# A change to a kernel

A Trainium2 kernel in Tile. Each change is traced through the code before it is run; then its result is given, and at the end why.

## The inputs

From the reference program:

~~~python
D_MODEL = 1024
BATCH = 1
SEQ = 512
DEPTH = 2
GRID_W = 64
CTX_LEN = 256
N_MIXERS = 4
EPS = 1e-6
F32 = jnp.float32
ML_HEADS = 4
ML_DK = 256
ML_DV = 512
ML_QK = ML_HEADS * ML_DK
ML_INNER = ML_HEADS * ML_DV
ML_CHUNK = 64
ML_SPLITS = (ML_QK, 2 * ML_QK, 2 * ML_QK + ML_INNER, 2 * ML_QK + 2 * ML_INNER, 2 * ML_QK + 3 * ML_INNER)
ML_PROJ = 2 * ML_QK + 3 * ML_INNER + 4 * ML_HEADS
AT_HEADS = 16
AT_KV_HEADS = 4
AT_GROUP = AT_HEADS // AT_KV_HEADS
AT_HEAD_DIM = 64
AT_WINDOW = 128
AT_BLOCK = 128
AT_Q = AT_HEADS * AT_HEAD_DIM
AT_KV = AT_KV_HEADS * AT_HEAD_DIM
AT_SPLITS = (AT_Q, AT_Q + AT_KV, AT_Q + 2 * AT_KV)
AT_PROJ = 2 * AT_Q + 2 * AT_KV
ROPE_BASE = 10000.0
SC_WIDTH = D_MODEL
SC_KSIZE = 3
SC_PROJ = 4 * SC_WIDTH
HG_EXPAND = 128
HG_HEADS = D_MODEL // HG_EXPAND
HG_FDIM = HG_HEADS * HG_EXPAND
HG_IDIM = D_MODEL
HG_HEAD_I = HG_IDIM // HG_HEADS
HG_CHUNK = 64
HG_SPLITS = (HG_FDIM, 2 * HG_FDIM, 3 * HG_FDIM, 3 * HG_FDIM + HG_IDIM)
def setup_inputs(seed: int = 0) -> dict:
    key = jax.random.key(seed)
    ks = iter(jax.random.split(key, 40))
    def nrm(shape, scale):
        return scale * jax.random.normal(next(ks), shape, F32)
    n_a, n_b, n_c, n_d = (_layers_of(m) for m in range(N_MIXERS))
    d = D_MODEL
    f_bias = jnp.linspace(3.0, 6.0, ML_HEADS, dtype=F32)
    ml_gate_b = jnp.stack([nrm((n_a, ML_HEADS), 0.1), f_bias + nrm((n_a, ML_HEADS), 0.1),
                           nrm((n_a, ML_HEADS), 0.1), f_bias + nrm((n_a, ML_HEADS), 0.1)], axis=1)
    return {
        'x': nrm((BATCH, SEQ, d), 1.0),
        'c': nrm((BATCH, d), 1.0),
        'ctx': nrm((BATCH, CTX_LEN, d), 1.0),
        'c_ctx': nrm((d,), 1.0),
        'ada_w': nrm((DEPTH, d, 3 * d), 0.5 * d ** -0.5),
        'ada_b': nrm((DEPTH, 3 * d), 0.02),
        'norm_g': 1.0 + nrm((DEPTH, d), 0.02),
        'ml_w_in': nrm((n_a, d, ML_PROJ), d ** -0.5),
        'ml_gate_b': ml_gate_b,
        'ml_head_g': 1.0 + nrm((n_a, ML_INNER), 0.02),
        'ml_w_out': nrm((n_a, ML_INNER, d), ML_INNER ** -0.5),
        'at_w_in': nrm((n_b, d, AT_PROJ), d ** -0.5),
        'at_q_g': 1.0 + nrm((n_b, AT_HEAD_DIM), 0.02),
        'at_k_g': 1.0 + nrm((n_b, AT_HEAD_DIM), 0.02),
        'at_sink': nrm((n_b, AT_HEADS), 1.0),
        'at_w_out': nrm((n_b, AT_Q, d), AT_Q ** -0.5),
        'sc_w_in': nrm((n_c, d, SC_PROJ), d ** -0.5),
        'sc_conv_w': nrm((n_c, SC_KSIZE, SC_WIDTH), SC_KSIZE ** -0.5),
        'sc_conv_b': nrm((n_c, SC_WIDTH), 0.02),
        'sc_w_out': nrm((n_c, SC_WIDTH, d), SC_WIDTH ** -0.5),
        'hg_w_in': nrm((n_d, d, HG_PROJ), d ** -0.5),
        'hg_f_b': nrm((n_d, 2, HG_FDIM), 0.1),
        'hg_lb': nrm((n_d, 2, DEPTH, HG_FDIM), 0.1),
        'hg_head_g': 1.0 + nrm((n_d, HG_IDIM), 0.02),
        'hg_w_out': nrm((n_d, HG_IDIM, d), HG_IDIM ** -0.5),
    }
def setup_inputs(seed=0):
    import zlib
    import numpy as np
    out = dict(_drawn_inputs(seed))
    spreads = {}
    factors = {'ada_b': 3.611,
     'norm_g': 8.0,
     'ml_head_g': 8.0,
     'at_q_g': 8.0,
     'at_k_g': 8.0,
     'at_sink': 8.0}
    for name, (base, spread) in spreads.items():
        noise = np.random.default_rng([zlib.crc32(name.encode()), seed]).standard_normal(out[name].shape)
        drawn = base * np.exp(spread * noise) if base else spread * noise
        out[name] = __import__('jax').numpy.asarray(drawn.astype(out[name].dtype))
    for name, factor in factors.items():
        out[name] = (out[name] * factor).astype(out[name].dtype)
    return out
~~~

## The kernel

This version passes the check below. Parts that the changes do not touch are left out, as marked.

~~~python
from contextlib import ExitStack
import concourse.bass as bass
import concourse.tile as tile
from concourse import mybir
from concourse.masks import make_identity
from concourse._compat import with_exitstack
F32 = mybir.dt.float32
F32R = mybir.dt.float32r
BF16 = mybir.dt.bfloat16
I32 = mybir.dt.int32
AF = mybir.ActivationFunctionType
ALU = mybir.AluOpType
AX = mybir.AxisListType
P = 128
D = 1024
KT = D // P
TL = 512
TC = 256
T = TL + TC
EPS = 1e-6
NH0 = 4
MAGIC = 196608.0
CLAMP = 30.0
NEG = -30000.0
BIG = -(2.0**100)
RS0 = 1.34 * 2.0**62
PASSES = ((0, 0), (0, 1), (1, 0))
@with_exitstack
def hybrid_kernel(ctx: ExitStack, tc: tile.TileContext, a: dict, out: bass.AP, dbg=None):
    nc = tc.nc
    ve, se, ge, te, sy = nc.vector, nc.scalar, nc.gpsimd, nc.tensor, nc.sync
    dbg = dbg or {}
    sb = ctx.enter_context(tc.tile_pool(name="sb", bufs=1))
    dr = ctx.enter_context(tc.tile_pool(name="dr", bufs=1, space=bass.MemoryType.DRAM))
    sb0 = tc.alloc_tile_pool(name="sb0", bufs=1, reuse_waits="tile")
    ps0 = tc.alloc_tile_pool(name="ps0", bufs=1, space=bass.MemoryType.PSUM, reuse_waits="tile")
    cnt = [0]
    def mk(pool, shape, dt, tag, bufs=1, name=None):
        cnt[0] += 1
        return pool.tile(shape, dt, tag=tag, bufs=bufs, name=f"{name or tag}{cnt[0]}")
    def t_(shape, dt, tag, bufs=1):
        return mk(sb, shape, dt, tag, bufs)
    def t0(shape, dt, tag, bufs=1):
        return mk(sb0, shape, dt, tag, bufs)
    def big(name):
        return mk(ps0, [P, 1024], F32, "big", 3, name)
    def ch(name):
        return mk(ps0, [P, 1024], F32, "ch", 1, name)
    def tmp(n=T, dt=F32):
        return t0([P, n], dt, "tmp", 5)
    def f32(ap):
        return ap.bitcast(F32)
    def copy(eng, dst, src):
        if eng is se:
            se.copy(dst, src)
        else:
            eng.tensor_copy(dst, src)
    def split(src, hi, lo, he=None, le=None):
        copy(he or se, hi, src)
        return (le or ve).tensor_sub(lo, src, f32(hi))
    def tri(dst, src, d, nb):
        sgn = 1 - 2 * d
        ge.affine_select(out=dst, in_=src, pattern=[[0, nb], [sgn, P]], compare_op=ALU.is_ge,
                         fill=NEG, base=0, channel_multiplier=-sgn)
# ... lines 65 to 72 left out
    def ada0(i):
        st = stage[i % 11]
        sy.dma_start(st, a["ada"][0, i // 2, :, 1 - i % 2])
        return st
# ... lines 77 to 81 left out
    def load_x():
        xs = [t_([P, 4, T], F32, n) for n in ("xa", "xb")]
        for j in range(KT):
            sy.dma_start(xs[j // 4][:, j % 4], a["xin"][:, j])
        return xs, [xs[j // 4][:, j % 4] for j in range(KT)]
# ... lines 87 to 109 left out
    modc = t_([P, 2, 3, KT, 2], F32, "modc")
    bp1 = t_([P, 2, KT], F32, "bp1")
    ve.tensor_scalar(bp1, adab[:, :, 1], 1.0, None, op0=ALU.add)
    def load_w(src, le=None, he=None, raw=None):
        if raw is None:
            raw = t_([P, 1024], F32, "wraw", 2)
        sy.dma_start(raw, src)
        hi = t_([P, 1024], F32R, "whi", 3)
        lo = t_([P, 1024], F32R, "wlo", 3)
        split(raw, hi, lo, he, le)
        return [w.rearrange("p (k c) -> p k c", k=4) for w in (hi, lo)]
    def load_unit(arr, le=None):
        return [load_w(arr[hf], le) for hf in range(2)]
    def after(*insts):
        st = ExitStack()
        for i in insts:
            st.enter_context(tc.issue_after(getattr(i, "ins", i)))
        return st
    def mm3(outs, w, ms, first, last):
        for i, (s, m) in enumerate(PASSES):
            for o, mv in zip(outs, ms):
                te.matmul(o, w[s], mv[m], start=first and i == 0, stop=last and i == 2)
    def rsqrt(dst, v, y, w, prev=None):
        if prev is not None:
            with after(prev):
                tbl = se.preload_act_table_set("natural_log_exp_and_others")
            with after(tbl):
                se.activation(y, v, AF.Ln)
        else:
            se.activation(y, v, AF.Ln)
        exp = se.activation(y, y, AF.Exp, scale=-0.5)
        ve.tensor_mul(w, y, y)
        ve.scalar_tensor_tensor(w, w, -0.5, v, ALU.mult, ALU.mult)
        return exp, ve.scalar_tensor_tensor(dst, w, 1.5, y, ALU.add, ALU.mult)
    def dots(layer, part, j, src, c2, vecs=(0, 1), pool=()):
        for v in vecs:
            if v in pool:
                ge.tensor_mul(src, src, c2[:, v])
                se.activation(src, src, AF.Copy, accum_out=modc[:, layer, part, j, v : v + 1])
                continue
            junk = t0([P, 1024], BF16, "junk", 1)
            ve.tensor_tensor_reduce(
                out=junk, in0=src, in1=c2[:, v], scale=1.0, scalar=0.0,
                op0=ALU.mult, op1=ALU.add, accum_out=modc[:, layer, part, j, v : v + 1])
    def mod_fix(layer, part, j, nv=2):
        m = modc[:, layer, part, j, 0:nv]
        if part == 1:
            ve.tensor_scalar(m, m, bp1[:, layer, j : j + 1], ng[:, layer, j : j + 1], op0=ALU.add, op1=ALU.mult)
        else:
            ve.tensor_scalar(m, m, adab[:, layer, part, j : j + 1], None, op0=ALU.add)
    HL = HC = None
    def hparts(k, lat=True, cx=True):
        r = []
        if lat:
            r.append((HL[:, 0, k], HL[:, 1, k]))
        if cx:
            r.append((HC[:, 0, k], HC[:, 1, k]))
        return r
# ... lines 168 to 186 left out
    HL = t_([P, 2, KT, TL], F32R, "HL")
    HC = t_([P, 2, KT, TC], F32R, "HC")
# ... lines 189 to 200 left out
    for j in range(KT):
# ... lines 202 to 211 left out
        mul = (ge if j else ve).tensor_mul(xr, x[j], rstd)
# ... lines 213 to 220 left out
        for u in range(2):
            w = wq[u][j // 4]
            for f in range(2):
                c = slice(f * P, (f + 1) * P)
                mm3([acc[u][:, f * TL : (f + 1) * TL]], (w[0][:, j % 4, c], w[1][:, j % 4, c]), hparts(j, cx=False), st, sp)
                for i, (wi, m) in enumerate(PASSES):
                    te.matmul(acc[2][:, u * TL + f * TC : u * TL + (f + 1) * TC], w[wi][:, j % 4, c], HC[:, m, j],
                              start=False, stop=sp and f == 1 and i == 2)
    qkp = t0([P, 6144], F32R, "qkp")
    qk = qkp.rearrange("p (m f t) -> p m f t", m=4, f=2)
    for u in range(2):
        for f in range(2):
            split(acc[2][:, u * TL + f * TC : u * TL + (f + 1) * TC], qk[:, 2 * u, f, TL:T], qk[:, 2 * u + 1, f, TL:T])
    for f in range(2):
        for u in range(2):
            evac = split(acc[u][:, f * TL : (f + 1) * TL], qk[:, 2 * u, f, 0:TL], qk[:, 2 * u + 1, f, 0:TL])
    negM_d = dr.tile([64, T], F32, name="negM_d")
    mexp_d = dr.tile([64, T], F32, name="mexp_d")
    gcol = t0([P, 6, 8], F32, "gcol")
    ebcol = t0([P, 6, 8], F32, "ebcol")
    def gates(pg):
# ... lines 242 to 245 left out
        se.activation(i_, pg[64:128, 0:T], AF.Identity, bias=gb[64:128])
        ve.tensor_scalar(t2, f, CLAMP, 0.0, op0=ALU.add, op1=ALU.min)
        ve.tensor_scalar(f, f, -CLAMP, None, op0=ALU.max)
        se.activation(f, f, AF.Exp, scale=-1.0)
        se.activation(f, f, AF.Ln, bias=1.0)
        ve.tensor_sub(f, t2, f)
        ve.tensor_scalar(t2, f, MAGIC, MAGIC, op0=ALU.add, op1=ALU.subtract)
        ve.tensor_sub(f, f, t2)
        def scan(dst, src, op):
            for r, (c0, l0) in ((slice(0, 32), (slice(TL, T), slice(0, TL))),
                                (slice(32, 64), (slice(T - 1, TL - 1, -1), slice(TL - 1, None, -1)))):
                ve.tensor_tensor_scan(dst[r, c0], src[r, c0], src[r, c0], 0.0, op0=op, op1=ALU.bypass)
                last = dst[r, T - 1 : T] if r.start == 0 else dst[r, TL : TL + 1]
                ve.tensor_tensor_scan(dst[r, l0], src[r, l0], src[r, l0], last, op0=op, op1=ALU.bypass)
        scan(t3, t2, ALU.add)
        scan(t2, f, ALU.add)
        fa, fb = t3, t2
        ve.tensor_scalar(f, i_, MAGIC, MAGIC, op0=ALU.add, op1=ALU.subtract)
        ve.tensor_sub(i_, i_, f)
        ve.tensor_sub(f, f, fa)
# ... lines 266 to 270 left out
        se.activation(fa, fa, AF.Exp, scale=-1.0)
        ve.tensor_scalar(t4, t4, -1.0, None, op0=ALU.mult)
        sy.dma_start(negM_d, t4)
        sy.dma_start(mexp_d, fa)
        for src, dst in ((f, gcol), (i_, ebcol)):
            pt = ch("pgt")
# ... lines 277 to 279 left out
            for d in range(2):
                gates.last = ve.tensor_copy(dst[:, :, 4 * d : 4 * d + 4], p3[:, :, 32 * d : 32 * d + 4])
    def proj_ft(unit, f, name):
        pb = big(name)
        for k in range(KT):
            hi, lo = unit[k // 4]
            c = slice(f * P, (f + 1) * P)
            mm3((pb[:, 0:TL], pb[:, TL:T]), (hi[:, k % 4, c], lo[:, k % 4, c]), hparts(k), k == 0, k == KT - 1)
        return pb
    def q_k(h):
        qkp = t0([P, 6144], F32R, "qkp")
        v = qkp.rearrange("p (m f t) -> p m f t", m=4, f=2)
        for u in range(2):
            unit = load_unit(a["w0"][h, u])
            for f in range(2):
                pb = proj_ft(unit, f, "pqk")
                split(pb[:, 0:T], v[:, 2 * u, f], v[:, 2 * u + 1, f])
        return qkp, v
    def scores(v):
        s = t0([P, 3584], F32, "s")
        for b in (4, 5, 0, 1, 2, 3):
            pb = big("psc")
            ks = slice(b * P, (b + 1) * P)
            for f in range(2):
                w = (v[:, 2, f, ks], v[:, 3, f, ks])
                lat, cx = [[(v[:, 0, f, l:r], v[:, 1, f, l:r])] for l, r in ((0, TL), (TL, T))]
                if b < 4:
                    mm3((pb[:, 0:TL],), w, lat, f == 0, f == 1)
                else:
                    mm3((pb[:, 0:TL], pb[:, TL:T]), w, lat + cx, f == 0, f == 1)
            o, n = (b * TL, TL) if b < 4 else (2048 + (b - 4) * T, T)
            scores.last = se.mul(s[:, o : o + n], pb[:, 0:n], 0.0625)
        return s
    def decay(h, s, qkp):
        nM, nD = [None, None], [None, None]
        pbt = t0([P, 1792], F32, "pb")
        S4, S5 = s[:, 2048 : 2048 + T], s[:, 2048 + T : 2048 + 2 * T]
        B4, B5 = pbt[:, 512:1152], pbt[:, 1152:1792]
        def col(t, b, d):
            return t[:, b, 4 * d + h : 4 * d + h + 1]
        def rows(d):
            nM[d] = t0([P, T], F32, f"bc{d}")
            sy.dma_start(nM[d], negM_d[32 * d + h : 32 * d + h + 1].partition_broadcast(P))
            sy.dma_start(rowt[32 * d : 32 * d + 1], mexp_d[32 * d + h : 32 * d + h + 1])
            nD[d] = tmp()
            tri(nD[d].rearrange("p (b t) -> p b t", t=P), nM[d].rearrange("p (b t) -> p b t", t=P), d, 6)
        def ebl(d, b, *ranges):
            e = tmp()
            l, r = b * P, (b + 1) * P
            se.activation(e[:, l:r], nD[d][:, l:r], AF.Exp, bias=col(gcol, b, d))
            for lo, hi in ranges:
                se.activation(e[:, lo:hi], nM[d][:, lo:hi], AF.Exp, bias=col(gcol, b, d))
            return e
        def mul(dst, e, d, b, s_ap):
            ve.scalar_tensor_tensor(dst, e, col(ebcol, b, d), s_ap, ALU.mult, ALU.mult)
        n = 0
        def den_split(acc):
            hl = [tmp(T, F32R), tmp(T, F32R)]
            split(acc, hl[0], hl[1])
            return hl
        def den_mm(d, hl):
            nonlocal n
            for i in range(2):
                for lo, hi in ((0, TL), (TL, T)):
                    te.matmul(pd[:, lo:hi], sel[d], hl[i][:, lo:hi], start=(n == 0), stop=(n == 3))
                n += 1
        rows(1)
        acc = tmp()
        e = ebl(1, 4, (0, TL))
        mul(B4, e[:, 0:640], 1, 4, S4[:, 0:640])
        e = ebl(1, 5, (0, 640))
        mul(B5[:, 0:TL], e[:, 0:TL], 1, 5, S5[:, 0:TL])
        mul(S5[:, TL:640], e[:, TL:640], 1, 5, S5[:, TL:640])
        mul(B5[:, TL:640], e[:, 640:T], 1, 5, S5[:, 640:T])
        ge.tensor_add(acc[:, 0:TL], B4[:, 0:TL], B5[:, 0:TL])
        ge.tensor_add(acc[:, TL:640], B4[:, TL:640], S5[:, TL:640])
        ge.tensor_copy(acc[:, 640:T], B5[:, TL:640])
        for b in range(4):
            sj = s[:, b * TL : (b + 1) * TL]
            l, r = b * P, (b + 1) * P
            e = ebl(1, b, *([(0, l)] if b else []))
            mul(pbt[:, l:r], e[:, l:r], 1, b, sj[:, l:r])
            if b:
                mul(sj[:, 0:l], e[:, 0:l], 1, b, sj[:, 0:l])
                ge.tensor_add(acc[:, 0:l], acc[:, 0:l], sj[:, 0:l])
        ge.tensor_add(acc[:, 0:TL], acc[:, 0:TL], pbt[:, 0:TL])
        hl = den_split(acc)
        yield
        pd = ch("pden")
        den_mm(1, hl)
        rows(0)
        acc = tmp()
        e = ebl(0, 4, (0, TL), (640, T))
        mul(S4, e, 0, 4, S4)
        e = ebl(0, 5, (0, TL))
        mul(S5[:, 0:TL], e[:, 0:TL], 0, 5, S5[:, 0:TL])
        mul(S5[:, 640:T], e[:, 640:T], 0, 5, S5[:, 640:T])
        ge.tensor_add(acc[:, 0:TL], S4[:, 0:TL], S5[:, 0:TL])
        ge.tensor_copy(acc[:, TL:640], S4[:, TL:640])
        ge.tensor_add(acc[:, 640:T], S4[:, 640:T], S5[:, 640:T])
        for b in range(4):
            sj = s[:, b * TL : (b + 1) * TL]
            l, r = b * P, (b + 1) * P
            e = ebl(0, b, *([(r, TL)] if b < 3 else []))
            mul(sj[:, l:TL], e[:, l:TL], 0, b, sj[:, l:TL])
            ge.tensor_add(acc[:, l:TL], acc[:, l:TL], sj[:, l:TL])
        hl = den_split(acc)
        yield
        den_mm(0, hl)
        den = tmp()[0:64]
# ... lines 390 to 418 left out
        for b in (4, 5, 0, 1, 2, 3):
            o, n = (b * TL, TL) if b < 4 else (2048 + (b - 4) * T, T)
            hi, lo = qkp[:, o : o + n], plo[b]
            split(s[:, o : o + n], hi, lo, se, ge if b in (4, 0, 2) else ve)
            pl[b] = (hi, lo)
        yield pl
    def v_proj(h, vv):
        for u in range(2):
            unit = load_unit(a["w0"][h, 2 + u], ge)
            for tp in range(3):
                pb = big("pv")
                pbv = pb.rearrange("p (b c) -> p b c", b=2)
                for b in range(2):
                    n = 2 * tp + b
                    for k in range(KT):
                        hk = [(HL[:, m, k, n * P : (n + 1) * P] if n < 4 else HC[:, m, k, (n - 4) * P : (n - 3) * P])
                              for m in range(2)]
                        w = unit[k // 4]
                        mm3((pbv[:, b, 0:256],), hk, [(w[0][:, k % 4], w[1][:, k % 4])], k == 0, k == KT - 1)
                split(pbv[:, :, 0:256], *[m[:, 2 * tp : 2 * tp + 2, u * 256 : (u + 1) * 256] for m in vv])
                yield
    def pv(vv, pl, s):
        H = s[:, 0 : 4 * T].rearrange("p (e t) -> p e t", e=4)
        ss = tmp()
        for e in range(4):
            pb = big("ppv")
            ec = slice(e * P, (e + 1) * P)
            for n, b in enumerate((4, 5, 0, 1, 2, 3)):
                hi, lo = pl[b]
                for i, (v, m) in enumerate(((0, hi), (0, lo), (1, hi))):
                    te.matmul(pb[:, 0:TL], vv[v][:, b, ec], m[:, 0:TL], start=(n == 0 and i == 0), stop=(n == 5 and i == 2))
                    if b >= 4:
                        te.matmul(pb[:, TL:T], vv[v][:, b, ec], m[:, TL:T], start=(n == 0 and i == 0), stop=(n == 1 and i == 2))
            se.copy(H[:, e], pb[:, 0:T])
            if e == 0:
# ... lines 454 to 458 left out
        hl = [tmp(T, F32R), tmp(T, F32R)]
        split(ss, hl[0], hl[1])
        pb = ch("pss")
        for i in range(2):
            for lo, hi in ((0, TL), (TL, T)):
                te.matmul(pb[:, lo:hi], onesr, hl[i][:, lo:hi], start=(i == 0), stop=(i == 1))
        v = tmp()
        ve.tensor_scalar(v, pb[:, 0:T], 1.0 / 512, EPS, op0=ALU.mult, op1=ALU.add)
        r = t0([P, T], F32, "bc0")
        rsqrt(r, v, tmp(), tmp(), lastsq)
        for e in range(4):
            (ge if e % 2 else ve).tensor_mul(H[:, e], H[:, e], r)
        return H
    def o_z(h, finish, pre=None):
        if h:
            so_t = t0([P, 1536], F32, "pb")
            so_t = [so_t[:, 0:T], so_t[:, T : 2 * T]]
        else:
            xb = t_([P, 4, T], F32, "xb")
            so_t = [xb[:, 0], xb[:, 1]]
        for half in range(2):
            uo = load_unit(a["w0"][h, 4 + 2 * half])
            so = []
            for f in range(2):
# ... lines 483 to 486 left out
                if pre:
                    pre(2 * half + f, t)
            yield
            uz = load_unit(a["w0"][h, 5 + 2 * half])
            for f in range(2):
                e = 2 * half + f
                pb = proj_ft(uz, f, "pz")
                t = tmp() if h else xb[:, 2 + f]
                for l, r in [(TL, T), (0, TL)] if h == 3 and e == 3 else [(0, T)]:
                    se.activation(t[:, l:r], pb[:, l:r], AF.Tanh, scale=0.5)
                    ve.scalar_tensor_tensor(t[:, l:r], t[:, l:r], 1.0, pb[:, l:r], ALU.add, ALU.mult)
                    finish(e, t, so[f], l, r)
            yield
    def w_out(h, g, parts, done=None, ws=None):
        for u in range(4):
            hi, lo = ws[u] if ws else load_w(a["wo0"][h, u], ge)
            for f in range(2):
                dt = 2 * u + f
                pb = big("pwo")
                c = slice(f * P, (f + 1) * P)
                for e in range(4):
                    mm3([pb[:, l:r] for _, l, r in parts], (hi[:, e, c], lo[:, e, c]),
                        [(g[0][:, e, l:r], g[1][:, e, l:r]) for _, l, r in parts], e == 0, e == 3)
                for v, l, r in parts:
                    ve.scalar_tensor_tensor(x[dt][:, l:r], pb[:, l:r], modc[:, 0, 2, dt, v : v + 1], x[dt][:, l:r],
                                            ALU.mult, ALU.add)
                if done:
                    done(dt)
            yield
    LAT, CTX = (0, 0, TL), (1, TL, T)
    def run(gen):
        for _ in gen:
            pass
    gates(pg)
    s = scores(qk)
    ve.tensor_scalar(hg, hg, 0.25, None, op0=ALU.mult)
    todo = [(0, 2, j, 2) for j in range(KT)] + [(1, p, j, 2 if p < 2 else 1) for p in range(3) for j in range(KT)]
    stage = [vga[:, 2048:3072], t0([P, 1024], F32, "qkt")]
    def mods(n):
        for _ in range(min(n, len(todo))):
            layer, part, j, nv = todo.pop(0)
            st = stage[len(todo) % 2]
            sy.dma_start(st, a["ada"][layer, j, :, part])
            dots(layer, part, j, st, c2, range(nv), pool=(1,) if len(todo) > 18 else ())
            mod_fix(layer, part, j, nv)
    xa = t_([P, 4, T], F32, "xa")
    def keep(e, t, so, l, r):
        ve.scalar_tensor_tensor(xa[:, e], so, 1.0, t, ALU.add, ALU.mult)
    dec = decay(0, s, qkp)
    oz = o_z(0, keep)
    next(dec)
    next(oz)
    with after(gates.last, scores.last):
        mods(4)
    next(oz)
    next(dec)
    mods(6)
    next(oz)
    next(oz)
    pl = next(dec)
    stage[1] = t0([P, 1024], F32, "pb")
    mods(4)
# ... lines 549 to 553 left out
    H = pv(vv, pl, s)
    g = [m.rearrange("p (e t) -> p e t", e=4) for m in (t0([P, 3072], F32R, "vga"), vgb)]
    for e in range(4):
        t = tmp()
        ve.scalar_tensor_tensor(t, xa[:, e], hg[:, e : e + 1], H[:, e], ALU.mult, ALU.mult)
        split(t, g[0][:, e], g[1][:, e])
    xs, x = load_x()
    for h in range(1, NH0):
        qkp, qk = q_k(h)
        wo = w_out(h - 1, g, (LAT, CTX))
        next(wo)
        s = scores(qk)
        dec = decay(h, s, qkp)
        next(dec)
        next(wo)
        next(wo)
        next(dec)
        next(wo)
        vgs = [t0([P, 3072], F32R, n) for n in ("vga", "vgb")]
        vv = [m.rearrange("p (t e) -> p t e", t=6) for m in vgs]
        vp = v_proj(h, vv)
        next(vp)
        pl = next(dec)
        run(vp)
        H = pv(vv, pl, s)
        g = [m.rearrange("p (e t) -> p e t", e=4) for m in vgs]
        def pre(e, so, H=H):
            ve.scalar_tensor_tensor(so, so, 1.0, H[:, e], ALU.add, ALU.mult)
        def gated(e, t, so, l, r, g=g, h=h):
            t = t[:, l:r]
            ve.scalar_tensor_tensor(t, t, hg[:, 4 * h + e : 4 * h + e + 1], so[:, l:r], ALU.mult, ALU.mult)
            split(t, g[0][:, e, l:r], g[1][:, e, l:r])
        run(o_z(h, gated, pre))
    def sums(part, ss):
        _, l, r = part
        def done(dt):
            if dt == 0:
                se.activation(ss, x[0][:, l:r], AF.Square)
            else:
                sq = tmp()[:, 0 : r - l]
                done.last = se.activation(sq, x[dt][:, l:r], AF.Square)
                ve.tensor_add(ss, ss, sq)
        return done
    def norm1(part, ss, h1, prev):
        v, l, r = part
        n = r - l
        pb = ch("pstat")[:, 0:n]
        te.matmul(pb, ones, ss, start=True, stop=True)
        w = tmp()[:, 0:n]
        ve.tensor_scalar(w, pb, 1.0 / D, EPS, op0=ALU.mult, op1=ALU.add)
        rsqrt(ss, w, tmp()[:, 0:n], tmp()[:, 0:n], prev)
        for j in range(KT):
            xr, hf = tmp()[:, 0:n], tmp()[:, 0:n]
            (ge if j % 3 else ve).tensor_mul(xr, x[j][:, l:r], ss)
            ve.tensor_scalar(hf, xr, modc[:, 1, 1, j, v : v + 1], modc[:, 1, 0, j, v : v + 1], op0=ALU.mult, op1=ALU.add)
            split(hf, h1[:, 0, j], h1[:, 1, j])
    ssc, ssl = t0([P, TC], F32, "bc0"), t0([P, TL], F32, "bc1")
    w3a, w3s = t0([P, 6, 4, 256], F32R, "qkp"), t0([P, 3584], F32R, "s")
    w3b = w3s[:, 0:2048].rearrange("p (m k c) -> p m k c", m=2, k=4)
    ws = []
    for u in range(4):
        hi, lo = (w3a[:, 2 * u], w3a[:, 2 * u + 1]) if u < 3 else (w3b[:, 0], w3b[:, 1])
        raw = t_([P, 1024], F32, "wraw", 2)
        sy.dma_start(raw, a["wo0"][3, u])
        split(raw.rearrange("p (k c) -> p k c", k=4), hi, lo)
        ws.append((hi, lo))
    kunit = load_unit(a["w1"][0])
    vunit = [load_w(a["w1"][1, 0])]
    pbt = t0([P, 1792], F32R, "pb")
    raw = t_([P, 1024], F32, "wraw", 2)
    sy.dma_start(raw, a["w1"][1, 1])
    vh = [pbt[:, 0:1024], w3s[:, 2048:3072]]
    split(raw, *vh)
    vunit.append([m.rearrange("p (k c) -> p k c", k=4) for m in vh])
    sums_c, sums_l = sums(CTX, ssc), sums(LAT, ssl)
    run(w_out(3, g, (CTX,), sums_c, ws))
    HC = t_([P, 2, KT, TC], F32R, "HC")
    norm1(CTX, ssc, HC, sums_c.last)
    run(w_out(3, g, (LAT,), sums_l, ws))
    HL = t_([P, 2, KT, TL], F32R, "HL")
    norm1(LAT, ssl, HL, sums_l.last)
    ps0.release()
    sb0.release()
    sb1 = tc.alloc_tile_pool(name="sb1", bufs=1, reuse_waits="tile")
    ps1 = tc.alloc_tile_pool(name="ps1", bufs=1, space=bass.MemoryType.PSUM, reuse_waits="tile")
    def t1(shape, dt, tag, bufs=1):
        return mk(sb1, shape, dt, tag, bufs)
    def tmp1():
        return t1([P, TL], F32, "tmp1", 4)
    def bank(name, tag="b1", bufs=2):
        return mk(ps1, [P, 512], F32, tag, bufs, name)
    sy.dma_start(xs[0][:, :, TL:T], a["cs"])
    cos, sin = xs[0][:, 0:2, TL:T], xs[0][:, 2:4, TL:T]
    def two(ap):
        return ap.rearrange("p (a b) -> p a b", a=2)
    gn = t1([P, 4], F32, "gn")
    sy.dma_start(gn, a["gn"])
    ve.tensor_scalar(gn[:, 0:2], gn[:, 0:2], 0.125, None, op0=ALU.mult)
    snk = t1([P, 16], F32, "snk")
    sy.dma_start(snk, a["snk"].partition_broadcast(P))
    nsnk = t1([P, 16], F32, "nsnk")
    ve.tensor_scalar(nsnk, snk, -1.0, None, op0=ALU.mult)
    bd = t1([P, P], F32, "bd")
    sy.dma_start(bd, a["bd"])
    mraw = t1([P, 3, P], F32, "tmp1", 4)
    ge.memset(mraw, 0.0)
    for i in range(2):
        sgn = 1 - 2 * i
        ge.affine_select(out=mraw[:, 2 * i], in_=mraw[:, 2 * i], pattern=[[sgn, P]], compare_op=ALU.is_ge, fill=BIG,
                         base=0, channel_multiplier=-sgn)
# ... lines 664 to 666 left out
    ve.tensor_copy(identr, ident)
    def proj1(unit, cx, dsts):
        for k in range(KT):
            w = unit[k // 4]
            for f, dst in enumerate(dsts):
                c = slice(f * P, (f + 1) * P)
                mm3((dst,), (w[0][:, k % 4, c], w[1][:, k % 4, c]), hparts(k, lat=not cx, cx=cx), k == 0, k == KT - 1)
    def heads4(unit, cx, g0, en):
        n = TC if cx else TL
        pa, pb = bank("Lq")[:, 0:n], bank("Lq")[:, 0:n]
        proj1(unit, cx, (pa, pb))
        qa, qb = t1([P, TL], F32, "qa")[:, 0:n], t1([P, TL], F32, "qb")[:, 0:n]
        s0, s1 = tmp1()[:, 0:n], tmp1()[:, 0:n]
        se.activation(s0, pa, AF.Square)
        se.mul(qa, pa, gn[:, g0 : g0 + 1])
        lastsq = se.activation(s1, pb, AF.Square)
        se.mul(qb, pb, gn[:, g0 + 1 : g0 + 2])
        en.tensor_add(s0, s0, s1)
        return qa, qb, s0, lastsq
    def rope(qa, qb, en):
        t, u = tmp1(), tmp1()
        en.tensor_mul(two(u), two(qb), sin)
        en.tensor_mul(two(t), two(qa), sin)
        en.tensor_mul(two(qa), two(qa), cos)
        en.tensor_mul(two(qb), two(qb), cos)
        ve.tensor_sub(qa, qa, u)
        ve.tensor_add(qb, qb, t)
    def regroup(qa, qb, n):
        hl = dr.tile([2, 64, 4, n], F32, name=f"hl{cnt[0]}")
        hi = t1([P, 2, TL], F32R, "qhi")[:, :, 0:n]
        for o, q in enumerate((qa, qb)):
            lo = q.bitcast(F32R)
            split(q, hi[:, o], lo)
            for m, src in enumerate((hi[:, o], lo)):
                sy.dma_start(hl[m, 32 * o : 32 * o + 32].rearrange("q i t -> (q i) t"), f32(src))
        return hl
    K1 = t1([P, 2, T], F32R, "K1")
    K2 = t1([P, 4, T], F32R, "K2")
    V = t1([P, 6, 4, P], F32R, "V")
    def keys(unit, part):
        v, l, r = part
        n = r - l
        qa, qb, s0, lastsq = heads4(unit, v == 1, 2, ve)
        yield
        pn = bank("Lss")[:, 0:n]
        te.matmul(pn, bd, s0, start=True, stop=True)
        v_, y, w = tmp1()[:, 0:n], tmp1()[:, 0:n], tmp1()[:, 0:n]
        ve.tensor_scalar(v_, pn, 1.0 / 64, EPS, op0=ALU.mult, op1=ALU.add)
        rsqrt(w, v_, y, w, lastsq)
        ve.tensor_mul(qa, qa, w)
# ... lines 717 to 720 left out
        for odd in range(2):
            b = 64 * odd
            for dst, m, p in ((K2[:, odd::2, l:r], 1, b), (K2[:, odd::2, l:r], 0, 64 - b), (K1[:, :, l:r], 0, b)):
                ge.dma_start(dst[p : p + 64], hl[m, :, odd::2])
        yield
    def values(unit, blocks):
        for b in blocks:
            pv_ = bank("Lv", "loc", 2)[:, 0:256]
            for k in range(KT):
                hk = [(HL[:, m, k, b * P : (b + 1) * P] if b < 4 else HC[:, m, k, (b - 4) * P : (b - 3) * P])
                      for m in range(2)]
                w = unit[k // 4]
                mm3((pv_,), hk, [(w[0][:, k % 4], w[1][:, k % 4])], k == 0, k == KT - 1)
            p3 = pv_.rearrange("p (g e) -> p g e", g=4)
            split(p3, V[:, b, :, 0:64], V[:, b, :, 64:128])
    def queries(g):
        unit = load_unit(a["w1"][2 + 2 * g], ge if g else ve)
        qa, qb, s0, _ = heads4(unit, False, 0, ge if g else ve)
        yield
        pn = bank("Lss")[:, 0:16]
        for n in range(4):
            te.matmul(pn[:, 4 * n : 4 * n + 4], s0[:, n * P : (n + 1) * P], bd[:, 0:4], start=True, stop=True)
        nrm = t1([P, 3, 16], F32, "nrm", 2)
        v, y, w = nrm[:, 0], nrm[:, 1], nrm[:, 2]
        ve.tensor_scalar(v, pn, 1.0 / 64, EPS, op0=ALU.mult, op1=ALU.add)
        ve.tensor_scalar(y.bitcast(I32), v.bitcast(I32), 1, 0x3FFFFFFF, op0=ALU.logical_shift_right, op1=ALU.bitwise_xor)
        ve.tensor_scalar(y, y, RS0, None, op0=ALU.mult)
        for _ in range(3):
            ve.tensor_mul(w, y, y)
            ve.scalar_tensor_tensor(w, w, -0.5, v, ALU.mult, ALU.mult)
            ve.scalar_tensor_tensor(y, w, 1.5, y, ALU.add, ALU.mult)
        rope(qa, qb, ge if g else ve)
        hl = regroup(qa, qb, TL)
        Q = t1([P, 4, TL], F32R, "Q", 2)
        for m in range(2):
            p = 64 * (m ^ g % 2)
            ge.dma_start(Q[p : p + 64], hl[m])
        yield Q, y
    kc = keys(kunit, CTX)
    next(kc)
    values(vunit, (4, 5))
    vh = t1([P, 2, 4, 256], F32R, "Q", 2)
    raw = t_([P, 1024], F32, "wraw", 2)
    sy.dma_start(raw, a["w1"][1, 1])
    split(raw.rearrange("p (k c) -> p k c", k=4), vh[:, 0], vh[:, 1])
    vunit[1] = (vh[:, 0], vh[:, 1])
    kl = keys(kunit, LAT)
    next(kc)
    next(kl)
    next(kl)
    q0 = queries(0)
    next(q0)
    values(vunit, (0, 1, 2, 3))
    Qs, szs, Gs, wos = {0: next(q0)}, {}, {}, {}
    prow = t_([P, 6, 640], F32, "HC")
    prow2 = t1([P, 2, 640], F32, "prow2")
    prn = [0]
    szt = t1([P, 4, TC], F32, "szt")
    def prob():
        i = prn[0] % 8
        prn[0] += 1
        return prow[:, i] if i < 6 else prow2[:, i - 6]
    def gate_z(g):
        unit = load_unit(a["w1"][3 + 2 * g], ge if g else ve)
        sz = xs[1][:, :, TL:T] if g % 2 else szt
        for f in range(2):
            pz = bank("Lz")
            for k in range(KT):
                w = unit[k // 4]
                c = slice(f * P, (f + 1) * P)
                mm3((pz,), (w[0][:, k % 4, c], w[1][:, k % 4, c]), hparts(k, cx=False), k == 0, k == KT - 1)
            t = sz[:, 2 * f : 2 * f + 2]
            se.activation(t, two(pz), AF.Tanh, scale=0.5)
            ve.scalar_tensor_tensor(t, t, 1.0, two(pz), ALU.add, ALU.mult)
            yield sz
    def front(g, n, Q, rq):
        base = slice(0, 64) if g % 2 == 0 else slice(64, 128)
        lo_b, hi_b = max(n - 1, 0), min(n + 1, 3)
        c0, c1 = (lo_b - n + 1) * P, (hi_b - n + 2) * P
        k0, k1 = lo_b * P, (hi_b + 1) * P
        ts = slice(n * P, (n + 1) * P)
        nmx = t1([P, 3, 4], F32, "negm", 3)
        sums = t1([P, 2, 4], F32, "sums", 3)
        pr = [prob() for _ in range(4)]
        for p2 in range(2):
            pc = bank("Lcx", "cx", 1)
            locs = []
            for e in range(2):
                i = 2 * p2 + e
                lc = bank("Lsc", "loc", 2)
                locs.append(lc)
                te.matmul(lc[:, c0:c1], Q[:, i, ts], K2[:, g, k0:k1], start=True, stop=False)
                te.matmul(lc[:, c0:c1], Q[base, i, ts], K1[base, g // 2, k0:k1], start=False, stop=False)
                if 0 < n < 3:
                    lv = lc.rearrange("p (b t) -> p b t", b=2)[:, :, 0:P]
                    te.matmul(lv, identr, mask[:, 0:3:2], start=False, stop=True)
                elif n == 0:
                    te.matmul(lc[:, P : 3 * P], identr, mask[:, 1:3], start=False, stop=True)
                else:
                    te.matmul(lc[:, 0 : 2 * P], identr, mask[:, 0:2], start=False, stop=True)
                dst = pc[:, e * TC : (e + 1) * TC]
                te.matmul(dst, Q[:, i, ts], K2[:, g, TL:T], start=True, stop=False)
                te.matmul(dst, Q[base, i, ts], K1[base, g // 2, TL:T], start=False, stop=True)
                ve.tensor_reduce(nmx[:, 0, i : i + 1], lc[:, c0:c1], axis=AX.X, op=ALU.max, negate=True)
            ve.tensor_reduce(nmx[:, 1, 2 * p2 : 2 * p2 + 2], pc.rearrange("p (e c) -> p e c", e=2),
                             axis=AX.X, op=ALU.max, negate=True)
            h2 = slice(2 * p2, 2 * p2 + 2)
            nm2 = nmx[:, 2, h2]
            ve.tensor_tensor(nm2, nmx[:, 0, h2], nmx[:, 1, h2], op=ALU.min)
            ve.tensor_mul(nm2, nm2, rq[:, 4 * n + 2 * p2 : 4 * n + 2 * p2 + 2])
            ve.tensor_tensor(nm2, nm2, nsnk[:, 4 * g + 2 * p2 : 4 * g + 2 * p2 + 2], op=ALU.min)
            for e in range(2):
                i = 2 * p2 + e
                nm, r = nmx[:, 2, i : i + 1], rq[:, 4 * n + i : 4 * n + i + 1]
                se.activation(pr[i][:, c0:c1], locs[e][:, c0:c1], AF.Exp, bias=nm, scale=r, accum_out=sums[:, 0, i : i + 1])
                se.activation(pr[i][:, 384:640], pc[:, e * TC : (e + 1) * TC], AF.Exp, bias=nm, scale=r,
                              accum_out=sums[:, 1, i : i + 1])
        es = t1([P, 4], F32, "es", 2)
        ve.tensor_add(es, snk[:, 4 * g : 4 * g + 4], nmx[:, 2])
        se.activation(es, es, AF.Exp)
        ve.tensor_add(es, es, sums[:, 0])
        ve.tensor_add(es, es, sums[:, 1])
        ve.reciprocal(es, es)
        for i in range(4):
            for l, r in ([(c0, 640)] if n < 3 else [(c0, c1), (384, 640)]):
                ve.tensor_scalar(pr[i][:, l:r], pr[i][:, l:r], es[:, i : i + 1], None, op0=ALU.mult)
        return pr
    def back(g, n, pr, sz, G):
        lo_b, hi_b = max(n - 1, 0), min(n + 1, 3)
        c0, c1 = (lo_b - n + 1) * P, (hi_b - n + 2) * P
        ts = slice(n * P, (n + 1) * P)
        po = bank("Lpv", "po", 1)
        blocks = [(c, lo_b + i) for i, c in enumerate(range(c0, c1, P))] + [(384, 4), (512, 5)]
        for bi, (c, kb) in enumerate(blocks):
            pt = bank("LT", "T", 2)
            for i in range(4):
                te.transpose(pt[:, i * P : (i + 1) * P], pr[i][:, c : c + P], ident)
            hl = t1([P, 2, 512], F32R, "PT", 2)
            split(pt, hl[:, 0], hl[:, 1])
            for m in range(2):
                te.matmul(po, V[:, kb, g], hl[:, m], start=(bi == 0 and m == 0), stop=(bi == len(blocks) - 1 and m == 1))
        ot = t1([P, 2, P], F32, "ot")
        o2 = t1([P, 2, P], F32, "o2")
        pov = po.rearrange("p (a b t) -> p a b t", a=2, b=2)
        for e in range(2):
            pp = slice(64 * e, 64 * e + 64)
            se.copy(ot[pp], pov[0:64, :, e])
            ve.tensor_add(o2[pp], ot[pp], pov[64:128, :, e])
        ve.scalar_tensor_tensor(o2, o2, 0.5, sz[:, n // 2 : 4 : 2, P * (n % 2) : P * (n % 2) + P], ALU.mult, ALU.mult)
        split(o2, G[:, 0, :, ts], G[:, 1, :, ts])
    def w_out1(g, G):
        for u in range(2):
            w = [m.rearrange("p a b -> p (a b)").rearrange("p (e c) -> p e c", e=2) for m in load_w(a["wo1"][g, u], ge)]
            for f in range(4):
                dt = 4 * u + f
                pb = bank("Lwo")
                c = slice(f * P, (f + 1) * P)
                for e in range(2):
                    mm3((pb,), (w[0][:, e, c], w[1][:, e, c]), [(G[:, 0, e], G[:, 1, e])], e == 0, e == 1)
                ve.scalar_tensor_tensor(x[dt][:, 0:TL], pb, modc[:, 1, 2, dt, 0:1], x[dt][:, 0:TL], ALU.mult, ALU.add)
                if g == 3:
                    sy.dma_start(out[dt], x[dt][:, 0:TL])
            yield
    steps = [(g, n) for g in range(4) for n in range(4)]
    z0 = gate_z(0)
    next(z0)
    szs[0] = next(z0)
    pr = front(0, 0, *Qs[0])
    qg = zg = None
    for i, (g, n) in enumerate(steps):
        if n == 0:
            Gs[g] = t1([P, 2, 2, TL], F32R, "G", 2)
            if g < 3:
                qg, zg = queries(g + 1), gate_z(g + 1)
        if i + 1 < len(steps):
            g1 = steps[i + 1][0]
            nxt = front(*steps[i + 1], *Qs[g1])
        back(g, n, pr, szs[g], Gs[g])
        pr = nxt
        if g < 3:
            if n == 0:
                next(qg)
            elif n == 1:
                next(zg)
                Qs[g + 1] = next(qg)
            elif n == 2:
                szs[g + 1] = next(zg)
        if g and n >= 2:
            next(wos[g - 1])
        if n == 3:
            wos[g] = w_out1(g, Gs[g])
    run(wos[3])
    ps1.release()
    sb1.release()
def layout(inp):
    import numpy as np
    d = {}
    C = np.ascontiguousarray
    xx = np.concatenate([inp["x"][0], inp["ctx"][0]], 0)
    d["xin"] = C(xx.T.reshape(KT, P, T).transpose(1, 0, 2))
    d["cc"] = C(np.concatenate([inp["c"], inp["c_ctx"][None]], 0))
    d["ada"] = C(inp["ada_w"].transpose(0, 2, 1).reshape(2, 3, KT, P, D).transpose(0, 2, 3, 1, 4))
    d["adab"] = C(inp["ada_b"].reshape(2, 3, KT, P).transpose(3, 0, 1, 2))
    d["ng"] = C(inp["norm_g"].reshape(2, KT, P).transpose(2, 0, 1))
    d["hg"] = C(inp["ml_head_g"][0].reshape(16, P).T)
    def unit(w):
        return w.reshape(2, 4, P, 256).transpose(0, 2, 1, 3).reshape(2, P, 1024)
    w = inp["ml_w_in"][0]
    u0 = []
    for h in range(NH0):
        q, k = w[:, 256 * h : 256 * h + 256], w[:, 1024 + 256 * h : 1280 + 256 * h]
        vv, o, z = (w[:, 2048 * (i + 1) + 512 * h : 2048 * (i + 1) + 512 * h + 512] for i in range(3))
        u0.append([unit(m) for m in (q, k, vv[:, :256], vv[:, 256:], o[:, :256], z[:, :256], o[:, 256:], z[:, 256:])])
    d["w0"] = C(np.array(u0))
    wg = np.zeros((KT, P, P), np.float32)
    gb = np.zeros((P, 1), np.float32)
    g = w[:, 8192:].reshape(KT, P, 4, 4)
    for r, j in ((0, 1), (32, 3), (64, 0), (96, 2)):
        wg[:, :, r : r + 4] = g[:, :, j]
        gb[r : r + 4, 0] = inp["ml_gate_b"][0, j]
    d["wg"] = C(wg.transpose(1, 0, 2).reshape(P, 1024))
    d["gb"] = gb
    d["wo0"] = C(inp["ml_w_out"][0].reshape(4, 4, P, 4, 256).transpose(0, 3, 2, 1, 4).reshape(4, 4, P, 1024))
    w = inp["at_w_in"][0]
    idx = np.arange(64).reshape(2, 32)
    def pick(c0, g):
        cols = [c0 + 64 * (4 * g + i) + idx[o] for o in range(2) for i in range(4)]
        cols = np.array(cols).reshape(2, 4, 32).transpose(0, 2, 1)
        return unit(w[:, cols.reshape(-1)])
    u1 = [pick(1024, 0), unit(w[:, 1280:1536])]
    for g in range(4):
        u1 += [pick(0, g), unit(w[:, 1536 + 256 * g : 1792 + 256 * g])]
    d["w1"] = C(np.array(u1))
    d["wo1"] = C(inp["at_w_out"][0].reshape(4, 2, P, 2, 512).transpose(0, 3, 2, 1, 4).reshape(4, 2, P, 1024))
    qg, kg = inp["at_q_g"][0].reshape(2, 32), inp["at_k_g"][0].reshape(2, 32)
    d["gn"] = C(np.stack([np.repeat(v, 4) for v in (qg[0], qg[1], kg[0], kg[1])], 1))
    d["bd"] = np.tile(np.eye(4, dtype=np.float32), (32, 32))
    d["snk"] = C(inp["at_sink"][0:1])
    t = np.arange(TL)
    freqs = np.power(np.float32(10000.0), -np.arange(16, dtype=np.float32) / np.float32(16))
    ang = np.concatenate([(t // 64).astype(np.float32)[:, None] * freqs, (t % 64).astype(np.float32)[:, None] * freqs], 1)
    d["cs"] = C(np.stack([np.repeat(np.cos(ang).T, 4, 0), np.repeat(np.sin(ang).T, 4, 0)], 1).astype(np.float32).reshape(P, 4, 256))
    return d
def kernel(**inputs):
# ... lines 965 to 967 left out
    arrays = layout({k: _np.asarray(v) for k, v in inputs.items()})
    nc = _bacc.Bacc("TRN2", target_bir_lowering=False, num_devices=1)
    aps = {k: nc.dram_tensor(k, v.shape, mybir.dt.from_np(v.dtype), kind="ExternalInput").ap() for k, v in arrays.items()}
    o = nc.dram_tensor("out_0_dram", (KT, P, TL), F32, kind="ExternalOutput").ap()
# ... lines 972 to 974 left out
    y = r.results[0]["out_0_dram"]
    return _np.ascontiguousarray(y.reshape(D, TL).T)[None]
~~~

## The check

Each version is built for the chip and then run in the instruction-level simulator with its race detector on. The run must end, and the outputs must be finite and agree with the reference within bounds. A version can fail by a data race, a semaphore race, a deadlock, NaN or inf, wrong values, a read of memory that it has not written, or a refusal by the build. The simulator fills memory that was never written with NaN and refuses most reads of bytes that still belong to an earlier tile. Tile gives a tile its slot at its first write; tiles of one tag take their slots in the order in which the code first writes them, while other ready work may be reordered; a deadlock over slots is found when the kernel is built.

## Change 1, to the kernel above

~~~diff
--- before.py
+++ after.py
@@ -783,13 +783,16 @@
     def gate_z(g):
         unit = load_unit(a["w1"][3 + 2 * g], ge if g else ve)
         sz = xs[1][:, :, TL:T] if g % 2 else szt
-        for f in range(2):
+        for half in range(2):
             pz = bank("Lz")
-            for k in range(KT):
-                w = unit[k // 4]
-                c = slice(f * P, (f + 1) * P)
-                mm3((pz,), (w[0][:, k % 4, c], w[1][:, k % 4, c]), hparts(k, cx=False), k == 0, k == KT - 1)
-            t = sz[:, 2 * f : 2 * f + 2]
+            ts = slice(256 * half, 256 * half + 256)
+            for f in range(2):
+                for k in range(KT):
+                    w = unit[k // 4]
+                    c = slice(f * P, (f + 1) * P)
+                    mm3((two(pz)[:, f],), (w[0][:, k % 4, c], w[1][:, k % 4, c]), [(HL[:, 0, k, ts], HL[:, 1, k, ts])],
+                        k == 0, k == KT - 1)
+            t = sz[:, half : 4 : 2]
             se.activation(t, two(pz), AF.Tanh, scale=0.5)
             ve.scalar_tensor_tensor(t, t, 1.0, two(pz), ALU.add, ALU.mult)
             yield sz
@@ -843,7 +846,11 @@
         ve.reciprocal(es, es)
         for i in range(4):
             for l, r in ([(c0, 640)] if n < 3 else [(c0, c1), (384, 640)]):
-                ve.tensor_scalar(pr[i][:, l:r], pr[i][:, l:r], es[:, i : i + 1], None, op0=ALU.mult)
+                row, k = pr[i][:, l:r], es[:, i : i + 1]
+                if i == 0:
+                    se.mul(row, row, k)
+                else:
+                    ve.tensor_scalar(row, row, k, None, op0=ALU.mult)
         return pr
     def back(g, n, pr, sz, G):
         lo_b, hi_b = max(n - 1, 0), min(n + 1, 3)
@@ -866,8 +873,11 @@
             pp = slice(64 * e, 64 * e + 64)
             se.copy(ot[pp], pov[0:64, :, e])
             ve.tensor_add(o2[pp], ot[pp], pov[64:128, :, e])
-        ve.scalar_tensor_tensor(o2, o2, 0.5, sz[:, n // 2 : 4 : 2, P * (n % 2) : P * (n % 2) + P], ALU.mult, ALU.mult)
-        split(o2, G[:, 0, :, ts], G[:, 1, :, ts])
+        last = (g, n) in LASTS
+        en = ve if last else ge
+        en.tensor_mul(o2, o2, sz[:, n // 2 : 4 : 2, P * (n % 2) : P * (n % 2) + P])
+        split(o2, G[:, 0, :, ts], G[:, 1, :, ts], se if last else ge, en)
+    ve.tensor_scalar(modc[:, 1, 2, :, 0:1], modc[:, 1, 2, :, 0:1], 0.5, None, op0=ALU.mult)
     def w_out1(g, G):
         for u in range(2):
             w = [m.rearrange("p a b -> p (a b)").rearrange("p (e c) -> p e c", e=2) for m in load_w(a["wo1"][g, u], ge)]
@@ -878,9 +888,27 @@
                 for e in range(2):
                     mm3((pb,), (w[0][:, e, c], w[1][:, e, c]), [(G[:, 0, e], G[:, 1, e])], e == 0, e == 1)
                 ve.scalar_tensor_tensor(x[dt][:, 0:TL], pb, modc[:, 1, 2, dt, 0:1], x[dt][:, 0:TL], ALU.mult, ALU.add)
-                if g == 3:
-                    sy.dma_start(out[dt], x[dt][:, 0:TL])
             yield
+    def w_out_last(G):
+        ws = [[m.rearrange("p a b -> p (a b)").rearrange("p (e c) -> p e c", e=2) for m in load_w(a["wo1"][3, u], ge)]
+              for u in range(2)]
+        for half in range(2):
+            ts = slice(256 * half, 256 * half + 256)
+            for u, w in enumerate(ws):
+                for fp in range(2):
+                    pb = bank("Lwo")
+                    for b in range(2):
+                        c = slice((2 * fp + b) * P, (2 * fp + b + 1) * P)
+                        for e in range(2):
+                            mm3((two(pb)[:, b],), (w[0][:, e, c], w[1][:, e, c]), [(G[:, 0, e, ts], G[:, 1, e, ts])],
+                                e == 0, e == 1)
+                    for b in range(2):
+                        dt = 4 * u + 2 * fp + b
+                        ve.scalar_tensor_tensor(x[dt][:, ts], two(pb)[:, b], modc[:, 1, 2, dt, 0:1], x[dt][:, ts],
+                                                ALU.mult, ALU.add)
+                        sy.dma_start(out[dt][:, ts], x[dt][:, ts])
+                yield
+    LASTS = ((3, 1), (3, 3))
     steps = [(g, n) for g in range(4) for n in range(4)]
     z0 = gate_z(0)
     next(z0)
@@ -905,11 +933,16 @@
                 Qs[g + 1] = next(qg)
             elif n == 2:
                 szs[g + 1] = next(zg)
-        if g and n >= 2:
+        if 0 < g < 3 and n >= 2 or g == 3 and n < 2:
             next(wos[g - 1])
-        if n == 3:
+        if n == 3 and g < 3:
             wos[g] = w_out1(g, Gs[g])
-    run(wos[3])
+        if g == 3 and n == 1:
+            wos[3] = w_out_last(Gs[3])
+        if g == 3 and n >= 2:
+            next(wos[3])
+        if g == 3 and n == 3:
+            run(wos[3])
     ps1.release()
     sb1.release()
 def layout(inp):
~~~

### Trace

1. The hunks in order.
 - `gate_z`: the outer loop becomes token halves. Both `f` groups share one `Lz` bank (tag b1), `HL` is read at `ts`, and `t = sz[:, half : 4 : 2]`.
 - `front`: row `i == 0` is scaled by `se.mul(row, row, k)`; rows 1 to 3 stay on `ve`.
 - `back`: the 0.5 goes, the product with `sz` runs on `ge` or `ve`, and the split into `G` uses `ge`/`ge` or `se`/`ve`.
 - `modc[:, 1, 2, :, 0:1]` is halved once, in place.
 - `w_out1` loses its output DMA. `w_out_last` is new: tags wraw, whi, wlo and b1, `x` columns by half, 16 output DMAs.
 - `LASTS` and new stepping of `wos` in the driver loop.

2. `gate_z` PSUM. For half 0, f = 0, the matmuls write `two(pz)[:, 0]`, columns 0:256, in 8 x 3 passes; start falls at k=0,i=0 and stop at k=7,i=2. f = 1 then starts in columns 256:512 of the same bank. Does that start damage group 0? The Trainium skill's PSUM page says a starting matmul clears the written-bits of the 2 KiB bank but leaves the data. Group 0 has had its last pass, since the `k` loop is inside the `f` loop, so nothing accumulates into it again. Group 1's later passes find their own bits set. 512 fp32 is exactly 2 KiB, one bank.

3. Layout of `sz`. Before, bank f held (half, column) and went to rows 2f and 2f+1. Now bank half holds (f, column) and goes to rows `half, half+2`. Element (f, half) lands in row 2f+half both ways. `back` reads `sz[:, n // 2 : 4 : 2]`: n=0 and 1 read rows 0,2; n=2 and 3 read rows 1,3. Shapes are [128,2,256] on both sides of the tanh and of the product.

4. Are both halves there before `back` reads? `z0` is advanced twice before the loop. For g+1, `next(zg)` comes at n=1 and at n=2 of g, both before n=0 of g+1. The target alternates between `szt` and `xs[1][:, :, TL:T]`. The last reader of the same buffer, `back(g-1, 3)`, is earlier in code, so Tile orders the overwrite behind it. `HL` was last written by `norm1` under this name and `hparts` read the same tile before.

5. `se.mul(row, row, k)`. Is a [128,1] tile scalar legal? `heads4` already calls `se.mul(qa, pa, gn[:, g0 : g0 + 1])`. `es` is finished by `ve.reciprocal`, a cross-engine dependency which Tile supplies. For n=0 the range is 128:640, for n=1 it is 0:640, for n=3 it is 0:256 and 384:640. All of it was written by the two Exp activations: for n=0 128:384 plus 384:640, for n=3 0:256 plus 384:640. The transposes in `back` read the same ranges after the scale.

6. `back` on `ge`. The operands `o2`, `sz` and `G` are all SBUF; the PSUM source `pov` is still read by `se.copy` and `ve.tensor_add` only. That keeps GpSimd off PSUM, which it cannot reach. `o2` is written by `ve` in two 64-partition halves, then multiplied in place by `ge`: a tracked dependency. The copy into `G[:, 0, :, ts]` is on `ge` and the subtraction reads `f32(hi)` on `ge`; each core works on its own 16 partitions and Tile orders the pair too.

7. Does a GpSimd copy into F32R give a proper high part? The output is declared F32R, and GpSimd already writes F32R low parts through `load_w(..., ge)`, which matmuls consume. The Trainium skill does not say how its rounding compares with ScalarE's. The low part is computed from the stored high part, so different rounding would be compensated.

8. The missing 0.5. `o2` is now twice the old value, so `G` high and low double and `pb` doubles. `modc[:, 1, 2, dt, 0:1]` is halved at the statement after `def back`, once, before the driver loop. Both output functions use it. Does another reader want the old value? `norm1` reads parts 1 and 0 only, and layer 0's gate is index 0. Is it complete by then? `mod_fix` with nv=1 writes it, driven from `mods`; some calls lie around the left-out lines 549 to 553. Old `w_out1` needed the same final values, and no printed `mods` call follows the halving. Only column 0 is touched, so the unwritten column 1 is not read. The new access is [128,8,1] on both sides.

9. `LASTS` is assigned before the first `back` call in the loop, so the closure resolves.

10. Driver stepping. g=1: n=2,3 advance wos[0]; g=2: n=2,3 advance wos[1]; wos[2] is created at g=2,n=3 and advanced at g=3,n=0 and 1. Each has two yields, and the second `next` runs the u=1 body to its end, so all eight `dt` are updated. wos[3] is created at g=3,n=1 after that advance. At n=1 the test `n >= 2` fails; n=2 runs half 0,u=0; n=3 runs half 0,u=1, then `run` executes half 1,u=0 and u=1. No StopIteration: wos[3] has four yields.

11. Does half 0 read written `G`? `G[..., 0:256]` comes from `back(3,0)` and `back(3,1)`, both earlier than n=2's step. Half 1 reads 256:512, written by `back(3,2)` and `back(3,3)`, and runs after the latter. (3,1) and (3,3) are in `LASTS` and use `se`/`ve`; mixed writers of disjoint columns are tracked.

12. Slots. `ws` holds two whi and two wlo of 3 at once, plus two wraw of 2, each raw freed by its split. Nothing else allocates these tags in g=3 after wos[2] ends: `queries` and `gate_z` are bounded by `g < 3`. For g<3 the order is as before: a unit of 2 at n=1, finished at n=2 by the second `next(zg)`, then one for `wos`. G tag, 2 slots: Gs[3] takes Gs[1]'s, whose reader wos[1] ended at g=2,n=3; Gs[2] stays until wos[2] ends, and no Gs[4] follows. No slot cycle appears.

13. `w_out_last` indices. `w[0]` is [128,2,512]; c = (2fp+b)*128 reaches 384:512. dt = 4u+2fp+b covers 0..7. Each bank has group b=0 finished (e=0,1; six passes) before b=1 starts, as in step 2. The PSUM read follows both groups. b1 has two slots, each read by `ve` before reuse.

14. Output. `x[dt][:, ts]` is updated after w_out1(0..2) changed the same columns, all earlier on `ve`. The DMA reads after that update; half 1 updates other columns. `out[dt][:, ts]` covers 0:256 and 256:512 for 8 tiles, disjoint and complete. `x` columns 0:512 do not meet cos/sin or `sz` at 512:768.

15. Weighing. Index maps, factor, generator order, slots and engine reach all close. The riskiest new access is the early read of `G[:, :, :, 0:256]` in `w_out_last`, closed by `if g == 3 and n >= 2:` standing after `back(3,1)`. What remains is the GpSimd copy to F32R and the unseen `mods` lines. The forecast is a pass.

Verdict before the run: it passes the check (chance of passing: 90 in 100).

### Result

The version passed the check.

## Why change 1 passed

A near version read memory that it had not written, or went out of bounds:

~~~text
RuntimeError: Attempt to read data for sbuf tensor modc20_114 (id: 25) accessed memory that's partially uninitialized
~~~

From that version to this one:

~~~diff
--- before.py
+++ after.py
@@ -878,5 +878,5 @@
         en.tensor_mul(o2, o2, sz[:, n // 2 : 4 : 2, P * (n % 2) : P * (n % 2) + P])
         split(o2, G[:, 0, :, ts], G[:, 1, :, ts], se if last else ge, en)
-    ve.tensor_scalar(modc[:, 1, 2], modc[:, 1, 2], 0.5, None, op0=ALU.mult)
+    ve.tensor_scalar(modc[:, 1, 2, :, 0:1], modc[:, 1, 2, :, 0:1], 0.5, None, op0=ALU.mult)
     def w_out1(g, G):
         for u in range(2):
@@ -934,5 +934,5 @@
             elif n == 2:
                 szs[g + 1] = next(zg)
-        if g and n >= 2:
+        if 0 < g < 3 and n >= 2 or g == 3 and n < 2:
             next(wos[g - 1])
         if n == 3 and g < 3:
@@ -940,4 +940,6 @@
         if g == 3 and n == 1:
             wos[3] = w_out_last(Gs[3])
+        if g == 3 and n >= 2:
+            next(wos[3])
         if g == 3 and n == 3:
             run(wos[3])
~~~

The easiest place to break was the one-time halving of the layer-1 output gate. `modc` is allocated `[P, 2, 3, KT, 2]`, but the `todo` list asks for `2 if p < 2 else 1` vectors in layer 1. For part 2, `dots` and `mod_fix` with `nv` = 1 therefore write column 0 only, and column 1 of each of the eight `j` is never written. The line `ve.tensor_scalar(modc[:, 1, 2, :, 0:1], modc[:, 1, 2, :, 0:1], 0.5, None, op0=ALU.mult)` reads exactly the eight written columns.

The near version took `modc[:, 1, 2]`, all 16 values per partition, eight of them unwritten. Its message names `modc20_114` as "partially uninitialized", which fits those columns. The deciding rule is the checker's refusal of unwritten memory, shown by the message; who writes what comes from the code.

The near version also differs in driver stepping: `if g and n >= 2:` and no `next(wos[3])`. Its message does not concern that. By the code, in g = 3 it would still advance `wos[2]` at n = 2 and 3 and run all four stages of `wos[3]` after `back(3, 3)`, so the order looks sound too (not run separately).

The trace in hindsight. The forecast was right. Step 8 decided it: it saw that `mod_fix` with nv=1 writes the gate and that "Only column 0 is touched, so the unwritten column 1 is not read." The near version's message bears this out. Recounts agree: 24 passes per `f` group in `gate_z`, six per group in `w_out_last`, four yields, 16 output DMAs. Step 8 leaned on the left-out lines beside `mods(4)` for the last gate writes, and the pass settles that they come in time. Step 7 left GpSimd's rounding to F32R to an argument about compensation; the pass settles that values stay within bounds in the simulator, and says nothing of the chip.

To carry over. When a change adds a whole-slice in-place operation on a tile filled piecewise, count which elements its writers fill, here through the `nv` argument, and compare that with the slice read.
